# A change to a kernel

A Trainium2 kernel in raw Bass. Each change is traced through the code before it is run; then its result is given, and at the end why.

## The inputs

From the reference program:

~~~python
D_MODEL = 1024
BATCH = 1
SEQ = 256
DEPTH = 1
N_HEADS = 8
QK_NOPE_DIM = 64
QK_ROPE_DIM = 32
V_HEAD_DIM = 64
Q_LORA_RANK = 384
KV_LORA_RANK = 256
ROPE_BASE = 10000.0
Q_BLOCK = 128
QK_DIM = QK_NOPE_DIM + QK_ROPE_DIM
ATTN_WIDTH = N_HEADS * V_HEAD_DIM
CONV_CHANNELS = 512
CONV_KERNEL = 31
N_GROUPS = 4
EXPERTS_PER_GROUP = 8
TOP_K_IN_GROUP = 2
D_EXPERT = 128
EPS = 1e-6
SPLIT_POINTS = tuple(int(v) for v in np.cumsum([Q_LORA_RANK, KV_LORA_RANK, QK_ROPE_DIM, 2 * CONV_CHANNELS]))
IN_COLS = Q_LORA_RANK + KV_LORA_RANK + QK_ROPE_DIM + 2 * CONV_CHANNELS + 2 * D_MODEL
DEPTH_2 = 2
CHUNK = 64
N_MIXERS = 2
GDN_QK_HEADS = 8
GDN_V_HEADS = 16
GDN_HEAD_DIM = 128
GDN_QK_WIDTH = GDN_QK_HEADS * GDN_HEAD_DIM
GDN_V_WIDTH = GDN_V_HEADS * GDN_HEAD_DIM
GDN_CONV_CH = 2 * GDN_QK_WIDTH + GDN_V_WIDTH
GDN_IN_WIDTH = GDN_CONV_CH + GDN_V_WIDTH + 2 * GDN_V_HEADS
CONV_WIDTH = 4
FOX_HEADS = 16
FOX_HEAD_DIM = 64
FOX_WIDTH = FOX_HEADS * FOX_HEAD_DIM
def setup_inputs(seed=0):
    out = dict(first_inputs(seed))
    for name, value in second_inputs(seed + 1).items():
        if name != "x":
            out[name + "_2"] = value
    return out
def setup_inputs(seed=0):
    import zlib
    import numpy as np
    out = dict(_drawn_inputs(seed))
    spreads = {}
    factors = {'ada_b': 3.096,
     'norm1_g': 8.0,
     'norm2_g': 5.966,
     'q_norm_g': 8.0,
     'kv_norm_g': 8.0,
     'conv_b': 8.0,
     'conv_ln_g': 8.0,
     'conv_ln_b': 8.0,
     'router_group_b': 8.0,
     'router_expert_b': 8.0,
     'final_norm_g': 2.706,
     'ada_b_2': 3.192,
     'a_norm_w_2': 3.118,
     'b_qn_w_2': 8.0,
     'b_kn_w_2': 8.0,
     'b_f_bias_2': 27.64}
    for name, (base, spread) in spreads.items():
        noise = np.random.default_rng([zlib.crc32(name.encode()), seed]).standard_normal(out[name].shape)
        drawn = base * np.exp(spread * noise) if base else spread * noise
        out[name] = __import__('jax').numpy.asarray(drawn.astype(out[name].dtype))
    for name, factor in factors.items():
        out[name] = (out[name] * factor).astype(out[name].dtype)
    return out
~~~

## The kernel

This version passes the check below. Parts that the changes do not touch are left out, as marked.

~~~python
from contextlib import ExitStack
import numpy as np
import concourse.bass as bass
from concourse import mybir
F32 = mybir.dt.float32
F32R = mybir.dt.float32r
I32 = mybir.dt.int32
ALU = mybir.AluOpType
ACT = mybir.ActivationFunctionType
AXX = mybir.AxisListType.X
T = 256
D = 1024
# ... lines 13 to 20 left out
CIDX = {n: i * 128 for i, n in enumerate(CONSTS)}
# ... lines 22 to 33 left out
RIDX = {}
# ... lines 35 to 97 left out
    for name, _, rows, cols in chunks():
# ... lines 99 to 102 left out
class Work:
# ... lines 104 to 114 left out
    def put(self, eng, waits, fn, key=None, by=1):
# ... lines 116 to 127 left out
        ws = []
        for k, v in need.items():
            if k == "pe" and eng == "pe":
                continue
            if self.seen[eng].get(k, 0) < v:
                self.seen[eng][k] = v
                ws.append((self.sem[k], v))
        self.count[key] += by
        self.q[eng].append((ws, fn, sem, by))
        return (key, self.count[key])
    def now(self, *engs):
        return [(e, self.count[e]) for e in engs if self.count.get(e)]
    def run(self, eng, e):
        for ws, fn, sem, by in self.q[eng]:
# ... lines 142 to 144 left out
def build_program(nc, ins, out):
    ctx = ExitStack()
    with ctx:
        W = Work(nc, ctx)
# ... lines 149 to 155 left out
        xT = sb("xT", [128, 8, T])
        hT = sb("hT", [128, 8, T])
        adaT = sb("adaT", [128, 48])
        ada2T = sb("ada2T", [128, 48])
        cact = sb("cact", [128, 16])
        modA = sb("modA", [128, 8])
        rstd = sb("rstd", [128, 2, T])
        small = sb("small", [128, 1024])
        tmpb = sb("tmpb", [128, 512])
        tmpc = sb("tmpc", [128, 512])
        sqn = sb("sqn", [128, 512])
        with ExitStack() as part:
            ring = part.enter_context(nc.sbuf_tensor("ring", [128, RING], F32))
        sb("ring_start", [128, LATE])
        xH2 = sb("xH2", [128, 8, T], F32R)
        xL2 = sb("xL2", [128, 8, T], F32R)
        wH2 = sb("wH2", [128, 2, 2048], F32R)
# ... lines 173 to 195 left out
        banks = [ctx.enter_context(nc.psum_tensor(f"bank{i}", [128, 512], F32)) for i in range(8)]
        def C(name, p=128, n=128):
            return cst[0:p, CIDX[name]:CIDX[name] + n]
        def vcol(name, j=0, n=1):
            return vec[:, VIDX[name] + j:VIDX[name] + j + n]
        def tt(eng, o, a, b, op, w):
            return W.put(eng, w, lambda e: e.tensor_tensor(o, a, b, op))
        def stt(o, a, s, b, op0, op1, w):
            return W.put("dve", w, lambda e: e.scalar_tensor_tensor(o, a, s, b, op0, op1))
        def ts(eng, o, a, s1, s2, op0, op1, w):
            if op1 is None:
                return W.put(eng, w, lambda e: e.tensor_scalar(o, a, s1, None, op0))
            return W.put(eng, w, lambda e: e.tensor_scalar(o, a, s1, s2, op0, op1))
        def act(o, a, func, w, scale=1.0, bias=0.0, accum=None):
            if accum is not None:
                return W.put("act", w, lambda e: e.activation(o, a, func, scale=scale, bias=bias, accum_out=accum))
            return W.put("act", w, lambda e: e.activation(o, a, func, scale=scale, bias=bias))
        def cp(eng, o, a, w):
            if eng == "act":
                return W.put("act", w, lambda e: e.activation(o, a, ACT.Copy))
            return W.put(eng, w, lambda e: e.tensor_copy(o, a))
# ... lines 217 to 220 left out
        def mms(lst, w):
            def fn(e):
                last = None
                for o, l, r, s, p in lst:
                    last = e.matmul(o, l, r, start=s, stop=p, skip_group_check=True)
                return last
            return W.put("pe", w, fn)
        def trs(lst, w):
            def fn(e):
                last = None
                for o, a in lst:
                    n = a.shape[0]
                    last = e.transpose(o, a, cst[0:n, CIDX["ident"]:CIDX["ident"] + n])
                return last
            return W.put("pe", w, fn)
        free = [(i, []) for i in range(8)]
        def take():
            i, w = free.pop(0)
            return i, w
        def give(i, *toks):
            free.append((i, list(toks)))
# ... lines 242 to 343 left out
        def root(o, p, scale, w):
            t = act(o, p, ACT.Ln, w, scale=scale, bias=epsc)
            return t, act(o, o, ACT.Exp, [t], scale=-0.5)
        epsc = cst[:, NCONST - 1:NCONST]
        class Stats:
# ... lines 349 to 369 left out
            def run(self, gen, lag=2):
# ... lines 371 to 373 left out
                while self.pend:
                    self.mm()
                assert self.n == 8
        t_sq = [None]
        def modulate(r, A, B, w, wfree, o, wx):
            out_t = []
            for k in range(8):
                t3 = stt(o[:, k, :], xT[:, k, :], A(k), r, ALU.mult, ALU.mult, [w, wfree, wx[k]])
                if B is not None:
# ... lines 383 to 388 stand in the diff
            give(S_.b, t1)
            t_sq[0] = S_.last
            return modulate(rstd[:, 0, :], A, B, [t2, wA], wfree, o, wx)
        def tile_mm(p, lhs, rhs, kt, w, each_k=None):
# ... lines 393 to 397 left out
        def linear(name, kt, rhs, wr, tiles, sink, rows=128, each_k=None):
# ... lines 399 to 420 left out
        def weave(main, *others):
            acc = [0.0] * len(others)
            for n_ in main:
                for i, (g, r) in enumerate(others):
                    acc[i] += r * (1 if n_ is None else n_)
                    while acc[i] >= 1:
                        acc[i] -= 1
                        next(g, None)
        H = lambda k: hT[:, k, :]
        def high(o, x, w):
            return act(o, x, ACT.Copy, w)
        def low(eng, o, x, h, w):
            return tt(eng, o, x, h.bitcast(F32), ALU.subtract, w)
        def three(p, wh_, wl_, xh, xl, start, stop):
            return [(p, wh_, xh, start, False), (p, wl_, xh, False, False), (p, wh_, xl, False, stop)]
        late = [n for n in order[order.index("gqk0a"):] if n not in ("ba", "ff")]
        split, used = {}, {}
        late_w = []
        def splitter():
            for i, name in enumerate(late):
                ap, tl_ = chunk(name, 1)
                split[name] = []
# ... lines 443 to 450 stand in the diff
                    yield
        spg = splitter()
        def ahead(name, n):
            i = late.index(name) + 1
            for _ in range(n):
                if i < len(late) and len(split.get(late[i], ())) < 4:
                    next(spg)
        def parts(name, kt):
            while len(split.get(name, ())) < 4:
                next(spg)
            s_ = late.index(name) % 2
            v = lambda x: x[:, s_, :].rearrange("p (k n) -> p k n", k=kt)
            return v(wH2), v(wL2), split[name]
        def split_x(src, w, engs=("dve", "pool"), at=0):
            out_ = []
            for k in range(src.shape[1]):
                wk = [w[k] if isinstance(w, list) and len(w) == src.shape[1] else w, x_free]
                a = high(xH2[:, at + k, :], src[:, k, :], wk)
# ... lines 469 to 493 stand in the diff
                p = banks[yb[n // 2][0]][:, 256 * (n % 2):256 * (n % 2) + 256]
                c = slice(128 * n, 128 * n + 128)
                lst = []
                for i, k in enumerate(ks):
                    lst += three(p, wh_[:, i, c], wl_[:, i, c], xH2[:, k, :], xL2[:, k, :],
                                 first and i == 0 and n % 2 == 0, last and i == 1)
                t = mms(lst, [ts_, tx_, yb[n // 2][1]])
                if n == 7:
                    used[name] = t
# ... lines 503 to 508 left out
        def staggered(gens, depth=2):
            gens = list(gens)
            live = []
            while gens or live:
                if gens and len(live) < depth:
                    live.append(gens.pop(0))
                for g_ in list(live):
                    try:
                        next(g_)
                    except StopIteration:
                        live.remove(g_)
                        continue
                    yield
                    if gens and len(live) < depth:
                        break
# ... lines 524 to 526 left out
        def partial(name, kts, src, w, yb, first, last, sink=None):
# ... lines 528 to 538 left out
        A = arena
# ... lines 540 to 582 left out
        ta = []
# ... lines 584 to 587 left out
        t1, tr1 = root(rstd[:, 0, :], banks[S1.b][:, 0:T], 1.0 / D, [S1.last, t_cos, t_sin])
        give(S1.b, t1)
        t_sq[0] = S1.last
        each(chain(*[ada1(j, ta) for j in range(4)]))
        close_ada()
        tA = ts("dve", modA[:, :], adaT[:, 8:16], 1.0, None, ALU.add, None, ta)
        tA = tt("dve", modA[:, :], modA[:, :], vcol("norm1_g", 0, 8), ALU.mult, [tA])
        th = modulate(rstd[:, 0, :], lambda k: modA[:, k:k + 1], lambda k: adaT[:, k:k + 1], [tr1, tA, ta], tmk, hT, [t_x] * 8)
# ... lines 596 to 652 left out
        for _ in linear("in0", 8, H, [th], [0, 128, 256, 384], sink_in0):
# ... lines 654 to 661 left out
        b, wb = take()
# ... lines 663 to 672 left out
                def sink(i, p, t, j=j):
                    tg[4 * j + i] = cp("dve" if i % 2 else "act", gat[:, 4 * j + i, :], p, [t, t_lat[0]])
                    return tg[4 * j + i]
# ... lines 676 to 733 left out
        b, wb = take()
        t = mms([(banks[b][0:96, 0:256], C("perm", 96, 96), krp[0:96, :], True, True)], [wb, tl[5], t_cst])
        t1 = tt("dve", sc3[64:96, 0, :], banks[b][64:96, 0:256], sinT, ALU.mult, [t, t_sin])
        give(b, t1)
        t2 = tt("dve", krp[64:96, :], krp[64:96, :], cosT, ALU.mult, [t, t_cos])
# ... lines 739 to 801 left out
        weave(staggered([attention1(h) for h in range(8)]), (gx_, 0.5), (gc_, 0.5))
# ... lines 803 to 808 left out
        b, wb = take()
# ... lines 810 to 815 left out
        t1, t2 = root(rs1, banks[b][:, 0:T], 1.0 / 512, [t])
# ... lines 817 to 836 left out
        tx = {}
        stats = []
        def add_x(col, tg_):
            def sink_at(base):
                def sink(j, p, t):
                    n = base + j
                    tx[n] = stt(xT[:, n, :], p, col(n), xT[:, n, :], ALU.mult, ALU.add, [t, tg_, tx.get(n)])
                    if stats:
                        stats[0].square(n, tx[n])
                    return tx[n]
# ... lines 847 to 849 left out
        w_w = W.now("pe", "dve", "act", "pool")
        tsu, tsd, t_up, t_dn = {}, {}, {}, {}
        def split_up(e):
            ap, tl_ = chunk(f"ex{e}", 1)
            a = high(upH[:, e % 2, :], ap[:, 0, 0:2048], [tl_, t_up.get(e - 2), w_w])
            tsu[e] = [low("pool", upL[:, e % 2, 1024 * i:1024 * i + 1024], ap[:, 0, 1024 * i:1024 * i + 1024],
                          upH[:, e % 2, 1024 * i:1024 * i + 1024], [a]) for i in range(2)]
        def split_down(e):
            ap, tl_ = chunk(f"ex{e}", 1)
            a = high(dnH[:, e % 2, :], ap[:, 0, 2048:3072], [tl_, t_dn.get(e - 2), w_w])
            tsd[e] = low("dve", dnL[:, e % 2, :], ap[:, 0, 2048:3072], dnH[:, e % 2, :], [a])
            done(f"ex{e}", [tsu[e], tsd[e]])
        te = high(eyeR[:, :], C("ident", 32, 32), [t_cst, w_w])
        stats.append(Stats())
        split_up(0)
        stats[0].run(chain(*[linear(f"wout{j}", 8, lambda k: yc[:, k, :], [[y2[i] for i in range(8)]], [0, 128, 256, 384],
# ... lines 866 to 881 stand in the diff
            gh_ = upH[:, e % 2, :].rearrange("p (w k n) -> p w k n", w=2, k=8)
            b, wb = take()
            for w_ in range(2):
                p = banks[b][:, 256 * w_:256 * w_ + 256]
                for k in range(8):
                    t = mms(three(p, gh_[:, w_, k, :], gl_[:, w_, k, :], xH[:, k, :], xL[:, k, :], k == 0, k == 7),
                            [tsu[e][w_], wb, txs[k]])
            t_up[e] = t
            return b, t
        def up_post(e, bt):
            b, t = bt
            s_, h_ = sil[:, e % 2, :], hid[:, e % 2, :]
            t1 = act(s_, banks[b][:, 0:256], ACT.Silu, [t, silr.get(e % 2), wh])
            t2 = tt("dve", s_, s_, banks[b][:, 256:512], ALU.mult, [t1])
# ... lines 896 to 903 left out
            a = high(hidH[:, e % 2, :], h_, [t3, wh])
            thid[e] = low("dve", hidL[:, e % 2, :], h_, hidH[:, e % 2, :], [a])
        def down(e):
            lst = []
            for n in range(8):
                lst += three(banks[yb[n // 2][0]][:, 256 * (n % 2):256 * (n % 2) + 256], dnH[:, e % 2, 128 * n:128 * n + 128],
                             dnL[:, e % 2, 128 * n:128 * n + 128], hidH[:, e % 2, :], hidL[:, e % 2, :],
                             e == 0 and n % 2 == 0, e == 31)
# ... lines 912 to 919 stand in the diff
        lst = [(banks[b][:, 36 * q:36 * q + 36], hT[:, k, 128 * q:128 * q + 128], ap[:, k, :], k == 0, k == 7)
               for q in range(2) for k in range(8)]
# ... lines 922 to 928 stand in the diff
        wR = W.now("act", "pool")
        lg = R[:, 0:72].rearrange("p (q n) -> p q n", q=2)
        tb = tt("dve", lg, banks[b][:, 0:72].rearrange("p (q n) -> p q n", q=2),
                row[:, 0:36].rearrange("p (o n) -> p o n", o=1).broadcast_to([128, 2, 36]), ALU.add, [t, t_row, wR])
        give(b, tb)
        def bc(ap_, n):
            return ap_.rearrange("p (q o) -> p q o", o=1).broadcast_to([128, 2, n])
# ... lines 936 to 949 left out
        t1 = tt("dve", g_d, gl, bc(g_mx, 4), ALU.subtract, [t])
        t1 = act(g_e, g_d, ACT.Exp, [t1])
        t1 = red(g_s, g_e, ALU.add, [t1])
        t1 = rcp(g_v, g_s, [t1])
        t2 = first_max(gl, 4, g_mx, g_oh, g_ix, g_mi, [t])
# ... lines 955 to 984 left out
        b, wb = take()
# ... lines 986 to 994 left out
        ta2, tag = [], []
        gad = chain(*[ada1(j, tag) for j in range(10, 12)], *[ada2(i, ta2) for i in range(12)])
        for _ in range(2):
# ... lines 998 to 1003 left out
        for e in range(3, 32):
            for _ in range(2):
                next(gad, None)
            if e < 31:
                split_up(e + 1)
            up_post(e, up_mm(e))
            down(e - 1)
            split_down(e)
# ... lines 1012 to 1018 stand in the diff
        for n in range(8):
            tx[n] = stt(xT[:, n, :], banks[yb[n // 2][0]][:, 256 * (n % 2):256 * (n % 2) + 256], adaT[:, 40 + n:41 + n],
                        xT[:, n, :], ALU.mult, ALU.add, [t, tag, tx[n]])
            if n % 2:
                give(yb[n // 2][0], tx[n])
            F1.square(n, tx[n])
# ... lines 1025 to 1027 left out
        t = ts("dve", modA[:, :], ada2T[:, 8:16], 1.0, None, ALU.add, None, [ta2, W.now("dve")])
        t = tt("dve", modA[:, :], modA[:, :], vcol("norm_w_2", 0, 8), ALU.mult, [t])
        tA = tt("dve", modA[:, :], modA[:, :], vcol("final_norm_g", 0, 8), ALU.mult, [t])
        wn = W.now("pe", "dve", "act")
        r1_, r2_ = rstd[:, 0, :], rstd[:, 1, :]
        t1, t2 = root(r1_, banks[F1.b][:, 0:T], 1.0 / D, [F1.last, wn])
        t3 = tt("dve", r2_, r1_, r1_, ALU.mult, [t2, wn])
        t3 = tt("dve", r2_, r2_, banks[F1.b][:, 256:512], ALU.mult, [t3])
        give(F1.b, t1, t3)
# ... lines 1037 to 1046 stand in the diff
            return S[:, 32 * i:32 * i + 32]
        def s3_(i):
            return s2(i).rearrange("p (q h) -> p q h", q=2)
        beta, gx, gm, gcs, gcol, egl, beg, bhf = s3_(0), s3_(1), s3_(2), s3_(3), s3_(4), s3_(5), s3_(6), s3_(7)
        glx = S[:, 256:320]
        gcT = S[0:16, 320:576]
        def decays():
# ... lines 1054 to 1060 left out
            t1 = act(beta, ps[:, :, 0:16], ACT.Exp, [t, wS], scale=-1.0)
            t2 = tt("dve", gx, ps[:, :, 16:32], row[:, RIDX["a_dt_bias_2"]:RIDX["a_dt_bias_2"] + 16]
                    .rearrange("p (o n) -> p o n", o=1).broadcast_to([128, 2, 16]), ALU.add, [t, t1, wS])
            give(b, t2)
            t1 = ts("dve", beta, beta, 1.0, None, ALU.add, None, [t1])
            t_beta = rcp(beta, beta, [t1])
# ... lines 1067 to 1086 left out
            t_beg = tt("dve", beg, gcol, beta, ALU.mult, [t8, t_beta])
            t_bhf = ts("dve", bhf, beta, 0.5, None, ALU.mult, None, [t_beta])
# ... lines 1089 to 1099 left out
        vz = A[:, 5120:7168].rearrange("p (k t) -> p k t", k=8)
        vbt = A[:, 8192:9216].rearrange("p (i q n) -> p i q n", i=4, q=2)
        kbg = A[:, 9216:10240].rearrange("p (i q n) -> p i q n", i=4, q=2)
        kdc = A[:, 10240:11264].rearrange("p (i q n) -> p i q n", i=4, q=2)
        qdc = A[:, 11264:12288].rearrange("p (i t) -> p i t", i=4)
        Lh = A[:, 12288:13312].rearrange("p (i q n) -> p i q n", i=4, q=2)
# ... lines 1106 to 1110 left out
        w_g0 = W.now("pe", "dve", "act", "pool")
        last_use = {("qk", -2): w_g0, ("qk", -1): w_g0, "vz": w_g0}
        sqn_free = [None]
        def conv4(dst, p, tile, t, wfree):
            wc = lambda k: vcol("a_conv_w_2", 4 * tile + k)
            a = act(dst, p, ACT.Copy, [t, wfree], scale=wc(3))
            for k in (2, 1, 0):
# ... lines 1118 to 1123 stand in the diff
            def fin(dst, a, key):
# ... lines 1125 to 1132 stand in the diff
                return r
            def sink_qk(j, p, t):
                tile = (2 * g + j) if j < 2 else (8 + 2 * g + j - 2)
                a = conv4(qk[:, j, :], p, tile, t, last_use[("qk", g - 2)])
                fin(qk[:, j, :], a, ("qk", j))
                return a
            def sink_v(j, p, t):
                a = conv4(vz[:, j, :], p, 16 + 4 * g + j, t, last_use["vz"])
                fin(vz[:, j, :], a, ("v", j))
                return a
            def sink_z(j, p, t):
# ... lines 1144 to 1157 stand in the diff
                s_ = 0.5 * float(np.float32(128.0 ** -0.5)) if pair == 0 else 0.5
                sqn_free[0] = stt(v_, v_, s_, sqn[:, :], ALU.mult, ALU.mult, [r2])
                tok["norm"] = tok.get("norm", []) + [sqn_free[0]]
            yield from gv
            yield from linear3(f"gz{g}", txs, sink_z)
            raw[g] = tok
        tok0 = {}
        identb = C("ident").rearrange("p (o n) -> p o n", o=1)
        tog = {}
        def core(g):
            tok = raw[g]
# ... lines 1169 to 1236 stand in the diff
            tQ = mms([(banks[bQ][:, 256 * i + 128 * q:256 * i + 128 * q + 128], qkn[:, i, 128 * q:128 * q + 128],
                       qkn[:, 2 + i, 128 * q:128 * q + 128], True, True) for i in range(2) for q in range(2)], [wQ])
            ta_ = []
            for i in range(4):
                ta_.append(tt("dve", Ein[:, i, :, :], banks[bQ][:, 256 * (i // 2):256 * (i // 2) + 256].rearrange("p (q n) -> p q n", q=2),
# ... lines 1242 to 1244 left out
            A8 = At[:, :, :, :].rearrange("p i q n -> p (i q) n")
            B8 = Bt[:, :, :, :].rearrange("p i q n -> p (i q) n")
            Lt8 = Lt[:, :, :, :].rearrange("p i q n -> p (i q) n")
            aT8 = aT[:, :, :, :].rearrange("p i q n -> p (i q) n")
            mb = lambda n_, k_: C(n_).rearrange("p (o n) -> p o n", o=1).broadcast_to([128, k_, 128])
            tA_, tB_, tLt, taT = [None] * 2, [None] * 2, [None] * 2, [None] * 2
# ... lines 1251 to 1263 stand in the diff
            tWr = [t_, t_]
            for l in range(1, 6):
                tW = [None] * 2
                for half in range(2):
                    b_, wb_ = take()
                    t_ = mms([(banks[b_][:, 128 * i:128 * i + 128], Lt8[:, 4 * half + i, :], A8[:, 4 * half + i, :], True, True)
                              for i in range(4)], [wb_, tA_[half], tLt[half]])
# ... lines 1271 to 1276 stand in the diff
                        b_, wb_ = take()
                        t_ = mms([(banks[b_][:, 128 * i:128 * i + 128], B8[:, 4 * half + i, :], W8[:, 4 * half + i, :], True, True)
                                  for i in range(4)], [wb_, tW[half], tB_[half]])
                        tA_[half] = cp("act", A8[:, 4 * half:4 * half + 4, :], banks[b_][:, :].rearrange("p (i n) -> p i n", i=4), [t_])
                        give(b_, tA_[half])
                    b_, wb_ = take()
                    t_ = mms([(banks[b_][:, 128 * i:128 * i + 128], W8[:, 4 * half + i, :], B8[:, 4 * half + i, :], True, True)
                              for i in range(4)], [wb_, tW[half], tB_[half]])
                    tWr[half] = t_
# ... lines 1286 to 1289 left out
            for half in range(2):
                b_, wb_ = take()
                t_ = trs([(banks[b_][:, 128 * i:128 * i + 128], E8[:, 4 * half + i, :]) for i in range(4)], [wb_, ta_])
# ... lines 1293 to 1299 left out
            for half in range(2):
                b_, wb_ = take()
                t_ = mms([(banks[b_][:, 128 * i:128 * i + 128], B8[:, 4 * half + i, :], vb8[:, 4 * half + i, :], True, True)
# ... lines 1303 to 1305 left out
                b_, wb_ = take()
# ... lines 1307 to 1312 left out
            for c in range(4):
# ... lines 1314 to 1340 left out
                if c % 2 == 1:
                    b_, wb_ = take()
# ... lines 1343 to 1349 left out
                    t_ = mms(lst, [wb_, tv, taT, tqd, tS])
# ... lines 1351 to 1354 left out
                    r1_, r2_ = root(tmpb[:, :], banks[b2_][:, :], 1.0 / 128, [t2_])
                    give(b2_, r1_)
                    o3 = og[:, 4 * g:4 * g + 4, 128 * q:128 * q + 128]
                    t3_ = stt(o3, banks[b_][:, :].rearrange("p (i n) -> p i n", i=4), vcol("a_norm_w_2"),
                              tmpb[:, :].rearrange("p (i n) -> p i n", i=4), ALU.mult, ALU.mult, [r2_, w0])
                    give(b_, t3_)
                    t4_ = stt(o3, o3, 0.5, sz[:, :, 128 * q:128 * q + 128], ALU.mult, ALU.mult, [t3_, tsz])
                    tog[(g, q)] = t4_
                    tog["st"] = [t3_]
                    yield
        weave(project(0), (gd := decays(), 0.7))
# ... lines 1366 to 1372 stand in the diff
        ogk = lambda k: og[:, k, :]
        x_free.extend(W.now("pe"))
        def out_proj(name, src, groups, toks, y_, first, last, sink=None):
            for n_, g in enumerate(groups):
                at_ = 4 * (g % 2)
                if g - 2 in xread:
                    x_free[:] = [xread[g - 2]]
                tt_ = split_x(src[:, 4 * g:4 * g + 4, :], toks(g), at=at_)
                for i in range(2):
                    yield from partial3(f"{name}{2 * g + i}", [at_ + 2 * i, at_ + 2 * i + 1], tt_, y_,
                                        first and n_ == 0 and i == 0, last and g == groups[-1] and i == 1, sink)
                xread[g] = W.now("pe")
        xread = {}
        ogt = lambda g: (tog[(g, 0)], tog[(g, 1)])
        nx = out_proj("ao", og, [0, 1, 2], lambda g: [tog[(g, 0)], tog[(g, 1)]], yo, True, False)
        weave(core(3), (nx, 0.56))
# ... lines 1389 to 1401 stand in the diff
        def forgets():
            ap, tlf = chunk("ff", 8)
            b, wb = take()
            t = mms([(banks[b][:, 16 * q:16 * q + 16], hT[:, k, 128 * q:128 * q + 128], ap[:, k, :], k == 0, k == 7)
                     for q in range(2) for k in range(8)], [tlf, wb, th])
            done("ff", t)
            yield
            t1 = tt("dve", fx, banks[b][:, 0:32].rearrange("p (q h) -> p q h", q=2),
                    row[:, RIDX["b_f_bias_2"]:RIDX["b_f_bias_2"] + 16].rearrange("p (o n) -> p o n", o=1).broadcast_to([128, 2, 16]),
                    ALU.add, [t, wF])
            give(b, t1)
            t2 = stt(fm, fx, -1.0, fx, ALU.mult, ALU.min, [t1])
            t2 = act(fm, fm, ACT.Exp, [t2])
            t2 = act(fm, fm, ACT.Ln, [t2], bias=1.0)
            t2 = stt(fx, fx, 0.0, fm, ALU.min, ALU.subtract, [t2])
# ... lines 1417 to 1445 left out
        thz = A[:, 15360:15872]
        w_f0 = W.now("pe", "act", "pool", "dve")
        ftok = {}
        def fproj(g):
            X = fsets[g % 2]
            wf = ftok.get(("end", g - 2), w_f0)
            tk = {}
# ... lines 1453 to 1459 stand in the diff
            for pair in range(2):
                v2_ = X["qk"][:, 2 * pair:2 * pair + 2, :].rearrange("p k t -> p (k t)")
                s2__ = X["sq"][:, 2 * pair:2 * pair + 2, :].rearrange("p k t -> p (k t)")
                r2__ = X["rs"][:, 2 * pair:2 * pair + 2, :].rearrange("p k t -> p (k t)")
                a = act(s2__, v2_, ACT.Square, [tk[2 * pair], tk[2 * pair + 1], wf])
                next(gv, None)
                yield
                b, t = stat(lambda i, s2__=s2__: s2__, 1, 512, [a], lhs=C("blk1"))
                r1, r2 = root(r2__, banks[b][:, :], 1.0 / 64, [t, wf])
# ... lines 1469 to 1477 left out
        def fvz(g, X, tk, wf):
            wh_, wl_, ts_ = parts(f"fvz{g}a", 8)
# ... lines 1480 to 1494 left out
            wh_, wl_, ts_ = parts(f"fvz{g}b", 8)
            b, wb = take()
            for j in range(2):
                c = slice(128 * j, 128 * j + 128)
                lst = []
                for k in range(8):
                    lst += three(banks[b][:, 256 * j:256 * j + 256], wh_[:, k, c], wl_[:, k, c], xH2[:, k, :], xL2[:, k, :],
                                 k == 0, k == 7)
                t = mms(lst, [ts_, wb])
                if j:
                    used[f"fvz{g}b"] = t
                ahead(f"fvz{g}b", 2)
# ... lines 1507 to 1515 stand in the diff
        def fhead(h):
            g, i = h // 4, h % 4
            X, tk = fsets[g % 2], ftok[g]
            if True:
                h, n = 4 * g + i, (4 * g + i) % 2
                hist = lambda key, d=2: ftok.get((key, h - d))
                r0 = 64 * (i % 2)
                qt, kt_ = X["qk"][r0:r0 + 64, i // 2, :], X["qk"][r0:r0 + 64, 2 + i // 2, :]
# ... lines 1524 to 1569 left out
        weave(fproj(0), (gd := forgets(), 0.7))
        each(gd)
        yo = None
        for g in range(4):
            if g < 3:
                nx = fproj(g + 1)
            else:
                yo = [take() for _ in range(4)]
                x_free[:] = W.now("pe")
# ... lines 1579 to 1585 stand in the diff
        stats.append(Stats(None, 4096, W.now("pe", "dve", "act", "pool")))
        stats[0].run(out_proj("bo", fo, [1], fot, yo, False, True, s3__(0)))
        tf = norm_mod(stats.pop(), lambda k: vcol("final_norm_w_2", k), None, [tx[k] for k in range(8)], [t_vec],
                      W.now("pe", "pool", "dve", "act"), o=hT)
        to = W.put("sp", [tf], lambda e: e.dma_start(out, hT[:, :, :]), key="out", by=16)
        block = ctx.enter_context(nc.Block())
        @block.sync
        def _(e):
# ... lines 1594 to 1596 left out
        def _(e):
            W.run("pe", e)
        @block.scalar
        def _(e):
            W.run("act", e)
        @block.vector
        def _(e):
            W.run("dve", e)
        @block.gpsimd
        def _(e):
# ... lines 1607 to 1663 left out
        dst = wts[off:off + 128 * k].reshape(128, k)
# ... lines 1665 to 1691 left out
~~~

## The check

Each version is built for the chip and then run in the instruction-level simulator with its race detector on. The run must end, and the outputs must be finite and agree with the reference within bounds. A version can fail by a data race, a semaphore race, a deadlock, NaN or inf, wrong values, a read of memory that it has not written, or a refusal by the build. The simulator fills memory that was never written with NaN and refuses most reads of bytes that still belong to an earlier tile.

## Change 1, to the kernel above

~~~diff
--- before.py
+++ after.py
@@ -383,6 +383,20 @@
                     t3 = act(o[:, k, :], o[:, k, :], ACT.Identity, [t3], bias=B(k))
                 out_t.append(t3)
             return out_t
+        def modulate2(r, A, B, w, wfree, wx, oh, ol, wo):
+            out_h, out_x = [], []
+            for k in range(8):
+                y = stt(hT[:, k, :], xT[:, k, :], A(k), r, ALU.mult, ALU.mult, [w, wfree, wx[k]])
+                a = act(oh[:, k, :], hT[:, k, :], ACT.Identity, [y, wo], bias=B(k))
+                l = stt(ol[:, k, :], hT[:, k, :], B(k), oh[:, k, :].bitcast(F32), ALU.add, ALU.subtract, [a, wo])
+                out_x.append(l)
+                out_h.append(ts("pool", hT[:, k, :], hT[:, k, :], B(k), None, ALU.add, None, [l]))
+            return out_h, out_x
+        def norm_mod2(S_, A, B, wx, wA, wfree, oh, ol, wo):
+            t1, t2 = root(rstd[:, 0, :], banks[S_.b][:, 0:T], 1.0 / D, [S_.last, wfree])
+            give(S_.b, t1)
+            t_sq[0] = S_.last
+            return modulate2(rstd[:, 0, :], A, B, [t2, wA], wfree, wx, oh, ol, wo)
         def norm_mod(S_, A, B, wx, wA, wfree, o=None):
             o = hT if o is None else o
             t1, t2 = root(rstd[:, 0, :], banks[S_.b][:, 0:T], 1.0 / D, [S_.last, wfree])
@@ -443,8 +457,11 @@
                 w = [used[late[i - 2]]] if i >= 2 else late_w
                 for q in range(4):
                     c = slice(512 * q, 512 * q + 512)
-                    a = high(wH2[:, i % 2, c], ap[:, 0, c], [tl_, w])
-                    eng = "dve" if name[0] in "fb" and q == 3 else "pool"
+                    if name[0] in "fab" and q == 0:
+                        a = cp("dve", wH2[:, i % 2, c], ap[:, 0, c], [tl_, w])
+                    else:
+                        a = high(wH2[:, i % 2, c], ap[:, 0, c], [tl_, w])
+                    eng = "dve" if (q == 3 and name[0] == "f") or (q % 2 and name[0] in "ab") or (q == 3 and i < 2) else "pool"
                     split[name].append(low(eng, wL2[:, i % 2, c], ap[:, 0, c], wH2[:, i % 2, c], [a]))
                     if q == 3:
                         done(name, list(split[name]))
@@ -469,25 +486,42 @@
                 out_.append(low(engs[k % 2], xL2[:, at + k, :], src[:, k, :], xH2[:, at + k, :], [a]))
             return out_
         x_free = []
-        def linear3(base, tx_, sink):
-            for h_ in range(2):
-                name = base + "ab"[h_]
+        def linear3(base, tx_, sink, first=False):
+            if first:
+                ws = [parts(base + x, 8) for x in "ab"]
+                bs = [take() for _ in range(4)]
+                for k in range(8):
+                    for j in range(4):
+                        wh_, wl_, ts_ = ws[j // 2]
+                        c = slice(128 * (j % 2), 128 * (j % 2) + 128)
+                        t = mms(three(banks[bs[j][0]][:, 0:256], wh_[:, k, c], wl_[:, k, c], xH2[:, k, :], xL2[:, k, :],
+                                      k == 0, k == 7), [ts_[k // 2], bs[j][1], tx_[k]])
+                    if k % 2:
+                        yield
+                used[base + "a"] = used[base + "b"] = t
+                ahead(base + "b", 4)
+                for j in range(4):
+                    give(bs[j][0], sink(j, banks[bs[j][0]][:, 0:256], t), t)
+                    if j % 2:
+                        yield
+                return
+            for j in range(4):
+                name = base + "ab"[j // 2]
                 wh_, wl_, ts_ = parts(name, 8)
+                c = slice(128 * (j % 2), 128 * (j % 2) + 128)
                 b, wb = take()
-                for s in range(2):
-                    c = slice(128 * s, 128 * s + 128)
-                    p = banks[b][:, 256 * s:256 * s + 256]
-                    for k in range(8):
-                        t = mms(three(p, wh_[:, k, c], wl_[:, k, c], xH2[:, k, :], xL2[:, k, :], k == 0, k == 7),
-                                [ts_[k // 2], wb, tx_[k]])
-                    if s:
-                        used[name] = t
-                    ahead(name, 2)
-                    yield
-                a = t
-                for s in range(2):
-                    a = sink(2 * h_ + s, banks[b][:, 256 * s:256 * s + 256], [t, a])
-                give(b, a, t)
+                p = banks[b][:, 0:256]
+                for k in range(8):
+                    t = mms(three(p, wh_[:, k, c], wl_[:, k, c], xH2[:, k, :], xL2[:, k, :], k == 0, k == 7),
+                            [ts_[k // 2], wb, tx_[k]])
+                    if k == 3:
+                        ahead(name, 1)
+                        yield
+                if j % 2:
+                    used[name] = t
+                ahead(name, 1)
+                give(b, sink(j, p, t), t)
+                yield
         def partial3(name, ks, tx_, yb, first, last, sink=None):
             wh_, wl_, ts_ = parts(name, 2)
             for n in range(8):
@@ -866,16 +900,13 @@
                                     s1(4 * j)) for j in range(2)]))
         t = ts("dve", modA[:, :], adaT[:, 32:40], 1.0, None, ALU.add, None, [ta, th])
         tA = tt("dve", modA[:, :], modA[:, :], vcol("norm2_g", 0, 8), ALU.mult, [t])
-        th = norm_mod(stats.pop(), lambda k: modA[:, k:k + 1], lambda k: adaT[:, 24 + k:25 + k], [tx[k] for k in range(8)],
-                      [tA, ta], W.now("pe", "pool"))
+        split_up(1)
+        th, txs = norm_mod2(stats.pop(), lambda k: modA[:, k:k + 1], lambda k: adaT[:, 24 + k:25 + k],
+                            [tx[k] for k in range(8)], [tA, ta], W.now("pe", "pool"), xH, xL, W.now("pe"))
         hid = A[:, 2048:2560].rearrange("p (k t) -> p k t", k=2)
         sil = A[:, 2560:3072].rearrange("p (k t) -> p k t", k=2)
         cT = small[0:32, 768:1024]
         wh = W.now("pe", "dve", "act", "pool")
-        txs = []
-        for k in range(8):
-            a = high(xH[:, k, :], hT[:, k, :], [th[k], w_w])
-            txs.append(low("dve" if k % 2 else "pool", xL[:, k, :], hT[:, k, :], xH[:, k, :], [a]))
         hidr, silr, thid, tcTs = {}, {}, {}, []
         def up_mm(e, each_k=None):
             gl_ = upL[:, e % 2, :].rearrange("p (w k n) -> p w k n", w=2, k=8)
@@ -912,8 +943,15 @@
             t = mms(lst, [thid[e], tsd[e], [w for _, w in yb] if e == 0 else None])
             hidr[e % 2] = t_dn[e] = t
             return t
-        split_up(1)
-        pend = {0: up_mm(0)}
+        bs = [take() for _ in range(2)]
+        for k in range(8):
+            for e in range(2):
+                for w_ in range(2):
+                    sl = slice(1024 * w_ + 128 * k, 1024 * w_ + 128 * k + 128)
+                    t = mms(three(banks[bs[e][0]][:, 256 * w_:256 * w_ + 256], upH[:, e, sl], upL[:, e, sl], xH[:, k, :],
+                                  xL[:, k, :], k == 0 and w_ == 0, k == 7), [tsu[e], bs[e][1], txs[k]])
+                t_up[e] = t
+        pend = {e: (bs[e][0], t) for e in range(2)}
         split_down(0)
         ap, tlr = chunk("rt", 8)
         b, wb = take()
@@ -922,7 +960,6 @@
         t = mms(lst, [tlr, wb, th])
         done("rt", t)
         split_up(2)
-        pend[1] = up_mm(1)
         split_down(1)
         pend[2] = up_mm(2)
         R = small
@@ -1012,7 +1049,7 @@
         each(gad)
         close_ada()
         late_w += [released[m] for m in order[order.index("gqk0a") - 12:order.index("gqk0a")]]
-        for _ in range(4):
+        for _ in range(8):
             next(spg)
         t = down(31)
         F1 = Stats(lambda k: vcol("final_norm_g", k))
@@ -1037,10 +1074,9 @@
         t_sq[0] = F1.last
         t4, t5 = root(r2_, r2_, 1.0 / D, [t3])
         t6 = tt("dve", r2_, r2_, r1_, ALU.mult, [t5])
-        th = modulate(r2_, lambda k: modA[:, k:k + 1], lambda k: ada2T[:, k:k + 1], [t6, tA, ta2], wn, hT,
-                      [tx[k] for k in range(8)])
+        th, txs = modulate2(r2_, lambda k: modA[:, k:k + 1], lambda k: ada2T[:, k:k + 1], [t6, tA, ta2], wn,
+                            [tx[k] for k in range(8)], xH2, xL2, late_w)
         tx = dict(enumerate(modulate(r1_, lambda k: vcol("final_norm_g", k), None, [t2], th, xT, [tx[k] for k in range(8)])))
-        txs = split_x(hT, th, engs=("dve", "pool"))
         S = small
         wS = W.now("pe", "act", "pool", "dve")
         def s2(i):
@@ -1118,6 +1154,10 @@
                 s = 3 - k
                 a = stt(dst[:, s:256], p[:, 0:256 - s], wc(k), dst[:, s:256], ALU.mult, ALU.add, [a])
             return a
+        def sigmoid(o, x, w):
+            t = act(o, x, ACT.Exp, w, scale=-1.0)
+            t = act(o, o, ACT.Ln, [t], bias=1.0)
+            return act(o, o, ACT.Exp, [t], scale=-1.0)
         def project(g):
             tok = {}
             qk = qks[g % 2]
@@ -1125,8 +1165,8 @@
                 i = tok.setdefault("count", 0)
                 tok["count"] += 1
                 tb_ = tmpc[:, 256 * (i % 2):256 * (i % 2) + 256]
-                th_ = act(tb_, dst, ACT.Tanh, [a, tok.get(("f", i - 2)), tok0.get(i % 2)], scale=0.5)
-                r = stt(dst, tb_, 1.0, dst, ALU.add, ALU.mult, [th_])
+                th_ = sigmoid(tb_, dst, [a, tok.get(("f", i - 2)), tok0.get(i % 2)])
+                r = stt(dst, tb_, 2.0, dst, ALU.mult, ALU.mult, [th_])
                 tok[("f", i)] = r
                 tok0[i % 2] = r
                 tok[key] = r
@@ -1144,14 +1184,15 @@
                 a = cp("act", vz[:, 4 + j, :], p, [t, last_use["vz"]])
                 fin(vz[:, 4 + j, :], a, ("z", j))
                 return a
-            yield from linear3(f"gqk{g}", txs, sink_qk)
+            yield from linear3(f"gqk{g}", txs, sink_qk, first=g == 0)
             gv = linear3(f"gv{g}", txs, sink_v)
             next(gv)
             for pair in range(2):
                 v_ = qk[:, 2 * pair:2 * pair + 2, :].rearrange("p k t -> p (k t)")
                 a = act(sqn[:, :], v_, ACT.Square, [tok[("qk", 2 * pair)], tok[("qk", 2 * pair + 1)], sqn_free[0]])
-                next(gv)
-                yield
+                for _ in range(2):
+                    next(gv)
+                    yield
                 b_, t_ = stat(lambda i: sqn[:, :], 1, 512, [a])
                 r1, r2 = root(sqn[:, :], banks[b_][:, 0:512], 0.25, [t_])
                 give(b_, r1)
@@ -1169,68 +1210,78 @@
             t_beta, t_glx, t_egl, t_beg, t_bhf, t_gcT, t_gc = (dec[k_] for k_ in ("beta", "glx", "egl", "beg", "bhf", "gcT", "gc"))
             w0 = W.now("pe", "dve", "act", "pool")
             qkn, tn_ = qks[g % 2], tok["norm"]
-            b_, wb_ = take()
-            tk = trs([(banks[b_][:, 256 * i + 128 * q:256 * i + 128 * q + 128], qkn[:, 2 + i, 128 * q:128 * q + 128])
-                      for i in range(2) for q in range(2)], [wb_, tn_])
-            kv4 = banks[b_][:, :].rearrange("p (i q n) -> p i q n", i=2, q=2)
-            tks = []
-            for i in range(4):
-                h = 4 * g + i
-                for q in range(2):
-                    a1 = ts("dve", kbg[:, i, q, :], kv4[:, i // 2, q, :], beg[:, q, h:h + 1], None, ALU.mult, None, [tk, t_beg, w0])
-                    a2 = ts("dve", kdc[:, i, q, :], kv4[:, i // 2, q, :], egl[:, q, h:h + 1], None, ALU.mult, None, [tk, t_egl, w0])
-                tks += [a1, a2]
-            give(b_, tks)
-            yield
-            tvb = []
-            for half in range(2):
+            tks, tvb = [], []
+            def token_major():
                 b_, wb_ = take()
-                t_ = trs([(banks[b_][:, 256 * i + 128 * q:256 * i + 128 * q + 128], vz[:, 2 * half + i, 128 * q:128 * q + 128])
-                          for i in range(2) for q in range(2)], [wb_, tok[("v", 2 * half)], tok[("v", 2 * half + 1)]])
-                v4 = banks[b_][:, :].rearrange("p (i q n) -> p i q n", i=2, q=2)
-                a = []
-                for i in range(2):
-                    h = 4 * g + 2 * half + i
+                tk = trs([(banks[b_][:, 256 * i + 128 * q:256 * i + 128 * q + 128], qkn[:, 2 + i, 128 * q:128 * q + 128])
+                          for i in range(2) for q in range(2)], [wb_, tn_])
+                kv4 = banks[b_][:, :].rearrange("p (i q n) -> p i q n", i=2, q=2)
+                mine = []
+                for i in range(4):
+                    h = 4 * g + i
                     for q in range(2):
-                        a.append(act(vbt[:, 2 * half + i, q, :], v4[:, i, q, :], ACT.Copy, [t_, t_bhf, w0], scale=bhf[:, q, h:h + 1]))
-                give(b_, a)
-                tvb += a
-                yield
+                        mine.append(ts("dve", kbg[:, i, q, :], kv4[:, i // 2, q, :], beg[:, q, h:h + 1], None, ALU.mult, None,
+                                       [tk, t_beg, w0]))
+                        mine.append(act(kdc[:, i, q, :], kv4[:, i // 2, q, :], ACT.Copy, [tk, t_egl, w0],
+                                        scale=egl[:, q, h:h + 1]))
+                    if i == 3:
+                        give(b_, list(mine))
+                    yield
+                tks.extend(mine)
+                for half in range(2):
+                    b_, wb_ = take()
+                    t_ = trs([(banks[b_][:, 256 * i + 128 * q:256 * i + 128 * q + 128], vz[:, 2 * half + i, 128 * q:128 * q + 128])
+                              for i in range(2) for q in range(2)], [wb_, tok[("v", 2 * half)], tok[("v", 2 * half + 1)]])
+                    v4 = banks[b_][:, :].rearrange("p (i q n) -> p i q n", i=2, q=2)
+                    a = []
+                    for i in range(2):
+                        h = 4 * g + 2 * half + i
+                        for q in range(2):
+                            a.append(act(vbt[:, 2 * half + i, q, :], v4[:, i, q, :], ACT.Copy, [t_, t_bhf, w0], scale=bhf[:, q, h:h + 1]))
+                    give(b_, a)
+                    tvb.extend(a)
+                    if half == 1:
+                        last_use["vz"] = [tsz, t_]
+                    yield
+                return
+            tmaj = token_major()
             tsz = cp("pool", sz[:, :, :], vz[:, 4:8, :], [[tok[("z", j)] for j in range(4)], w0])
-            last_use["vz"] = [tsz, W.now("pe")]
+            last_use.pop("vz", None)
             tE, tqd = [], []
             for half in range(2):
                 b_, wb_ = take()
                 t_ = mms([(banks[b_][:, 256 * i:256 * i + 256], C("ident", 16, 128)[:, h:h + 1].broadcast_to([16, 128]),
                            gcT, True, True) for i, h in enumerate((4 * g + 2 * half, 4 * g + 2 * half + 1))], [wb_, t_gcT])
-                a = act(tmpb[:, :], banks[b_][:, :], ACT.Exp, [t_, w0, tn_, tqd])
-                for i in range(2):
-                    tqd.append(tt("pool", qdc[:, 2 * half + i, :], qkn[:, half, :], tmpb[:, 256 * i:256 * i + 256],
-                                  ALU.mult, [a, tn_, w0]))
                 e_ = tt("dve", Ein[:, 2 * half:2 * half + 2, :, :].rearrange("p i q n -> p (i q) n"),
                         banks[b_][:, :].rearrange("p (i n) -> p i n", i=4),
-                        C("big").rearrange("p (o n) -> p o n", o=1).broadcast_to([128, 4, 128]), ALU.add, [a, tn_])
-                give(b_, e_)
+                        C("big").rearrange("p (o n) -> p o n", o=1).broadcast_to([128, 4, 128]), ALU.add, [t_, tn_, w0])
                 for i in range(2):
                     for q in range(2):
                         h = 4 * g + 2 * half + i
                         v_ = Ein[:, 2 * half + i, q, :]
                         tE.append(act(v_, v_, ACT.Exp, [e_, t_gc], scale=-1.0, bias=gcs[:, q, h:h + 1]))
+                a = act(tmpb[:, :], banks[b_][:, :], ACT.Exp, [t_, w0, tn_, tqd])
+                for i in range(2):
+                    tqd.append(tt("pool", qdc[:, 2 * half + i, :], qkn[:, half, :], tmpb[:, 256 * i:256 * i + 256],
+                                  ALU.mult, [a, tn_, w0]))
+                give(b_, e_, a)
                 yield
             bG, wG = take()
             tG = mms([(banks[bG][:, 256 * i + 128 * q:256 * i + 128 * q + 128], qkn[:, 2 + i, 128 * q:128 * q + 128],
                        qkn[:, 2 + i, 128 * q:128 * q + 128], True, True) for i in range(2) for q in range(2)], [wG, tn_])
             G4 = banks[bG][:, :].rearrange("p (i q n) -> p i q n", i=2, q=2)
-            tL = []
+            tL, tLi = [], []
+            L8 = Lh[:, :, :, :].rearrange("p i q n -> p (i q) n")
             for i in range(4):
                 for q in range(2):
                     tL.append(stt(Lh[:, i, q, :], G4[:, i // 2, q, :], beta[:, q, 4 * g + i:4 * g + i + 1], Ein[:, i, q, :],
-                                  ALU.mult, ALU.mult, [tG, tE, t_beta, w0]))
+                                  ALU.mult, ALU.mult, [tG, tE[4 * (i // 2):4 * (i // 2) + 4], t_beta, w0]))
+                if i % 2:
+                    j = i // 2
+                    tLi.append(tt("dve", L8[:, 4 * j:4 * j + 4, :], L8[:, 4 * j:4 * j + 4, :], identb.broadcast_to([128, 4, 128]),
+                                  ALU.add, [tL]))
             give(bG, tL)
-            L8 = Lh[:, :, :, :].rearrange("p i q n -> p (i q) n")
             E8 = Ein[:, :, :, :].rearrange("p i q n -> p (i q) n")
-            tLi = [tt("dve", L8[:, 4 * i:4 * i + 4, :], L8[:, 4 * i:4 * i + 4, :], identb.broadcast_to([128, 4, 128]), ALU.add, [tL])
-                   for i in range(2)]
             tEi = tt("pool", E8, E8, identb.broadcast_to([128, 8, 128]), ALU.add, [tL])
             yield
             bQ, wQ = take()
@@ -1251,13 +1302,13 @@
             for half in range(2):
                 r = slice(4 * half, 4 * half + 4)
                 b_, wb_ = take()
-                t_ = trs([(banks[b_][:, 128 * i:128 * i + 128], L8[:, 4 * half + i, :]) for i in range(4)], [wb_, tLi])
+                t_ = trs([(banks[b_][:, 128 * i:128 * i + 128], L8[:, 4 * half + i, :]) for i in range(4)], [wb_, tLi[half]])
                 P4 = banks[b_][:, :].rearrange("p (i n) -> p i n", i=4)
                 c_ = cp("act", Lt8[:, r, :], P4, [t_, w0])
                 tB_[half] = tt("dve", B8[:, r, :], P4, mb("m0T", 4), ALU.mult, [c_, w0])
                 give(b_, tB_[half])
                 tLt[half] = c_
-                tA_[half] = tt("dve", A8[:, r, :], L8[:, r, :], mb("m0", 4), ALU.mult, [tLi, w0])
+                tA_[half] = tt("dve", A8[:, r, :], L8[:, r, :], mb("m0", 4), ALU.mult, [tLi[half], w0])
                 yield
             tX = [t_] * 2
             W8 = L8
@@ -1271,6 +1322,7 @@
                     tW[half] = tt("dve", W8[:, 4 * half:4 * half + 4, :], banks[b_][:, :].rearrange("p (i n) -> p i n", i=4),
                                   mb(f"m{l}", 4), ALU.mult, [t_, tWr[half], tA_[half]])
                     give(b_, tW[half])
+                    next(tmaj, None)
                     yield
                 for half in range(2):
                     if l < 5:
@@ -1366,7 +1418,7 @@
         each(gd)
         for g in range(3):
             nx = project(g + 1)
-            weave(core(g), (nx, 0.29))
+            weave(core(g), (nx, 0.55))
             each(nx)
         s2_ = add_x(lambda n: ada2T[:, 16 + n:17 + n], ta2)
         yo = [take() for _ in range(4)]
@@ -1389,13 +1441,12 @@
         each(nx)
         stats.append(Stats(None, 5120, W.now("pe", "dve", "act", "pool")))
         stats[0].run(out_proj("ao", og, [3], lambda g: [tog[(g, 0)], tog[(g, 1)]], yo, False, True, s2_(0)))
+        parts("fqk0b", 8)
         ta3 = ta2
         t = ts("dve", modA[:, :], ada2T[:, 32:40], 1.0, None, ALU.add, None, [ta3, W.now("dve")])
         tA = tt("dve", modA[:, :], modA[:, :], vcol("norm_w_2", 8, 8), ALU.mult, [t])
-        th = norm_mod(stats.pop(), lambda k: modA[:, k:k + 1], lambda k: ada2T[:, 24 + k:25 + k], [tx[k] for k in range(8)],
-                      [tA, ta3], W.now("pe", "pool", "dve", "act"))
-        x_free[:] = W.now("pe")
-        txs = split_x(hT, th)
+        th, txs = norm_mod2(stats.pop(), lambda k: modA[:, k:k + 1], lambda k: ada2T[:, 24 + k:25 + k],
+                            [tx[k] for k in range(8)], [tA, ta3], W.now("pe", "pool", "dve", "act"), xH2, xL2, W.now("pe"))
         wF = W.now("pe", "act", "pool", "dve")
         fx, fm, cum = s3_(0), s3_(1), s3_(2)
         ncT = S[0:16, 320:576]
@@ -1453,7 +1504,7 @@
             def sink(j, p, t):
                 tk[j] = cp("act" if j % 2 else "dve", X["qk"][:, j, :], p, [t, wf])
                 return tk[j]
-            yield from linear3(f"fqk{g}", txs, sink)
+            yield from linear3(f"fqk{g}", txs, sink, first=g == 0)
             gv = fvz(g, X, tk, wf)
             next(gv)
             tn = []
@@ -1507,9 +1558,9 @@
                 yield
             tz1 = cp("act", X["z"][:, :, :].rearrange("p k t -> p (k t)"), banks[b][:, :], [t, wf])
             give(b, tz1)
-            tz2 = act(thz, X["z"][:, :, :].rearrange("p k t -> p (k t)"), ACT.Tanh, [tz1, ftok.get("thz"), wf], scale=0.5)
-            tk["z"] = stt(X["z"][:, :, :].rearrange("p k t -> p (k t)"), thz, 1.0, X["z"][:, :, :].rearrange("p k t -> p (k t)"),
-                          ALU.add, ALU.mult, [tz2])
+            tz2 = sigmoid(thz, X["z"][:, :, :].rearrange("p k t -> p (k t)"), [tz1, ftok.get("thz"), wf])
+            tk["z"] = stt(X["z"][:, :, :].rearrange("p k t -> p (k t)"), thz, 2.0, X["z"][:, :, :].rearrange("p k t -> p (k t)"),
+                          ALU.mult, ALU.mult, [tz2])
             ftok["thz"] = tk["z"]
             yield
         fs = S[:, 576:640]
@@ -1579,7 +1630,7 @@
                 xread.clear()
                 fot = lambda g_: [ftok[("o", h)] for h in range(8 * g_, 8 * g_ + 8)]
                 nx = out_proj("bo", fo, [0], fot, yo, True, False)
-            weave(staggered([fhead(4 * g + i) for i in range(4)]), (nx, 0.6))
+            weave(staggered([fhead(4 * g + i) for i in range(4)]), (nx, 0.9))
             ftok[("end", g)] = W.now("pe", "act", "pool", "dve")
             each(nx)
         s3__ = add_x(lambda n: ada2T[:, 40 + n:41 + n], ta3)
~~~

### Trace

1. The hunks in order.
 - `modulate2`/`norm_mod2`: new; touch `hT`, the high and low x splits, `rstd` and the stats bank.
 - `splitter`: some `wH2` quarters move to the dve, and more `wL2` quarters too.
 - `linear3`: one bank per tile, plus a `first` form with four banks.
 - Norm 2 now uses `norm_mod2`, and `split_up(1)` moves up.
 - Experts 0 and 1 are multiplied together in two banks.
 - Eight `next(spg)` instead of four.
 - GDN norm: `modulate2` with `late_w`.
 - `sigmoid` replaces Tanh in `fin` and `fvz`.
 - `project`: two `next(gv)` per pair.
 - `core`: `token_major` generator, `kdc` on act, `e_`/`a` reordered, finer `tE`/`tLi` waits, `last_use["vz"]` popped and set late.
 - Weave rates 0.55 and 0.9; `parts("fqk0b", 8)` early; `norm_mod2` before FoX.

2. `modulate2`. Is the in-place chain on `hT` ordered? `y` (dve) writes; `a` (act) waits `[y, wo]`; `l` (dve) waits `[a, wo]`; the pool add waits `[l]`. Every reader of the unbiased value precedes the pool write. All operands are in SBUF, so the pool is legal. Consumers of `hT` (the router) wait `th`, the pool tokens; matmuls on the splits wait `txs`, the dve tokens. Closed.

3. Norm 2 dropped `w_w` for `xH`, passing only `W.now("pe")`. Can an older arena access still be live? `split_up(0)` earlier put `high(upH..., [tl_, ..., w_w])` on the act queue, so the act engine has already waited for all of `w_w` before `a`; `l` waits `a`. Closed by that line.

4. Splitter. `cp("dve", wH2...)` and its `low` wait through `[a]`. Eight steps split i = 0 and 1, both with `late_w`, which is filled just before. For i = 2, `used["gqk0a"]` is needed: the `first` form sets both `used` entries before `ahead(base + "b", 4)`. In the ordinary form, `ahead(name, 1)` runs twice for each j, four times per chunk, and asks only for `used` of the chunk before `name`. `parts("fqk0b", 8)` comes after the last `ao` partial has set its `used`. No missing key. Pieces of 512 columns hold two k of 256, matching `ts_[k // 2]`.

5. Joint up product. `start` is `k == 0 and w_ == 0`, then w_ = 1, k = 0 goes without start. The Trainium skill's PSUM page says the first start clears the bits of the whole bank, so the second half overwrites at its first matmul and accumulates after. k = 3 accumulates in both halves; k = 7 ends them. `sl` = 1024*w_ + 128*k matches the `(w k n)` view. `pend` keeps the last token, a PE token that covers both banks. Closed.

6. Sigmoid. exp(-x), ln(1+e), exp(-ln) gives the logistic; `tb*2*x` equals `(tanh(x/2)+1)*x`. Overflow needs x below about -88, and these projections follow RMS norms, so it is unlikely. Each in-place act waits the one before.

7. `last_use.pop("vz", None)` against `sink_v`, which indexes `last_use["vz"]`. Does `project(g+1)` reach it first? Its `linear3` for qk yields eight times; the ninth `next` runs `next(gv)` and then the pair's `next(gv)`, which calls `sink_v(0)`. At 0.55 the ninth step comes after core yield 17. `token_major` sets the key on its sixth step. Core yields: two for `tE`, one after `tEi`, perhaps one in the omitted lines, two in the `m0` loop, then at most four per level if the omitted lines yield too. The sixth step is l = 3, half 1, before yield 16 at the latest under that reading. It closes narrowly, with part of the count in lines left out.

8. Late transposes of `qkn` and `vz`. May project(g+1) or (g+2) overwrite them? `conv4` first waits `t`, a matmul queued on the PE after those transposes, and the TensorE page says matmuls complete in program order. `tsz`, the pool's read, is in `last_use["vz"]`. Closed.

9. `Ein` and `tmpb`. `e_` (dve) and `a` (act) both read `banks[b_]`, and `e_` no longer waits `a`. Do they overlap? On the act queue the four Exps on `Ein`, which wait `[e_, t_gc]`, precede `a`; ScalarE's queue is strict FIFO, so `a` starts after `e_` is done. `give(b_, e_, a)` covers both. Closed.

10. `token_major`, first trip, i = 0, q = 0. The transposes fill one bank, token `tk`. Then
 `ts("dve", kbg[:, i, q, :], kv4[:, i // 2, q, :], ..., [tk, t_beg, w0])` and
 `act(kdc[:, i, q, :], kv4[:, i // 2, q, :], ACT.Copy, [tk, t_egl, w0], scale=...)`.
 Both read the same bank, all 128 partitions. Is there any edge between them? The dve one waits PE `tk`, `beg` and `w0`; the act one waits PE `tk`, `egl` and `w0`. Neither names the other's token, and `t_beg`, `t_egl` and `w0` are old. Nothing between them on either queue waits for the partner: for q = 1 and i = 1, 2, 3 the waits are the same. Before the change both scalings were on the dve, so one engine read the bank.

11. Can this pair be harmless because both are reads? The PSUM page says that ScalarE-read with VectorE-read on one bank and quadrant raises the collision, and that colliding readers mostly get wrong data. The kernel orders such readers on purpose: in `decays`, `t2` waits `t1` though its data do not need it; in the `m0` loop `tB_` waits `c_`; the old `e_` waited `a`; the old `linear3` passed `[t, a]` to the second sink. The new pair lacks exactly this edge.

12. The remaining places. `tE[4*(i//2):...]` holds the four tokens of that half; `tLi[half]` follows `tL`, which includes them. New `linear3` sinks have one tile per bank, so alternating dve/act in the FoX sink shares no bank. Vbt scalings are all on act. At norm 2 the banks come to two for the joint product, one for the router and one for `pend[2]`, the same number as before.

13. Weighing. Steps 2 to 9 close, step 7 with some dependence on omitted lines. Step 10 stays open: from core(0) on, both engines are released by the same `tk` and read one bank with no order. The doubt is whether the detector counts two reads as a bank conflict; the kernel's own serialising waits suggest it does. The forecast is a PSUM bank conflict on the `kbg`/`kdc` bank.

Verdict before the run: it fails with a data race (chance of passing: 33 in 100).

### Result

The version failed with a data race.

~~~text
PsumBankConflict: PSUM bank conflict (core 0): Activation READ(bank0) and the earlier DVE READ(bank0) both use PSUM bank 0, partitions 0-31, and nothing orders them: the earlier instruction is DVE instruction #803 and engine Activation is only synchronized with DVE instructions through #798.
Prior Instruction I-10981 : DVE TensorScalarPtr out=[dt.float32@arena_set+9344:[[17408, 128], [1, 128]]] in=[dt.float32@bank0_set+128:[[512, 128], [1, 128]], dt.float32@small_set+208:[[1024, 128], [1, 1]]] op0=AluOpType.mult reverse0=False op1=AluOpType.bypass reverse1=False apply_transpose=False is_tensor_scalar_addr=False is_scalar_tensor_tensor=False is_tensor_tensor_scan=False negate_second_output=False  update:S[s_dve]++1
Current Instruction I-8333 : ACT Activation wait:S[s_pe]>=910 out=[dt.float32@arena_set+10240:[[17408, 128], [1, 128]]] in=[dt.float32@bank0_set:[[512, 128], [1, 128]], 0, dt.float32@small_set+160:[[1024, 128], [1, 1]], 0] func=ActivationFunctionType.Copy  update:S[s_act]++1
~~~

## Trying a fix

Step 10 found it. DVE #803 is the `kbg` scaling for i = 0, q = 1 (arena 9216 + 128, bank0+128). The Activation read is `kdc`, q = 0 (arena 10240), waiting only `s_pe` >= 910. The repair needs edges both ways, since the next `kbg` read must also follow `kdc`.

~~~diff
--- before.py
+++ after.py
@@ -1222,6 +1222,6 @@
                     for q in range(2):
                         mine.append(ts("dve", kbg[:, i, q, :], kv4[:, i // 2, q, :], beg[:, q, h:h + 1], None, ALU.mult, None,
-                                       [tk, t_beg, w0]))
-                        mine.append(act(kdc[:, i, q, :], kv4[:, i // 2, q, :], ACT.Copy, [tk, t_egl, w0],
+                                       [tk, t_beg, w0, mine]))
+                        mine.append(act(kdc[:, i, q, :], kv4[:, i // 2, q, :], ACT.Copy, [tk, t_egl, w0, mine],
                                         scale=egl[:, q, h:h + 1]))
                     if i == 3:
~~~

`mine` holds every earlier scaling's token, so each `kdc` read waits the `kbg` read before it and each later `kbg` read waits the last `kdc`. All waits name instructions already queued, so no cycle arises, and the yields, banks and `last_use` timing stay as they were. The remaining risk is a fault later in the run that this one hid, in the reordered `core`, the FoX part or lines left out. Chance of passing: 80 in 100.

The patched version passed the check.

The run confirms that the `kbg`/`kdc` conflict is gone and that no later fault was hidden behind it in the simulator; the patched version was not run on a chip. The patch cures the fault: through `mine` the two engines take turns on the bank, and `kdc` stays on ScalarE as the change wanted. It gives up any overlap of the two engines' reads. Waits on an engine's own tokens add nothing needed across engines.

## Why change 1 failed

The rule is the PSUM page's, and the message agrees: two engines on one bank and quadrant must be ordered, reads against reads included. Before the change both scalings ran on VectorE, so one engine's queue kept these reads apart. The page measured the error and mostly wrong data for ScalarE and VectorE reads that overlap, so the results on a chip can be wrong too. This kernel was not run on one.

The trace in hindsight. Step 10 decided it, down to group 0 and i = 0; the reported VectorE partner is the q = 1 scaling, which that step's "for q = 1 and i = 1, 2, 3 the waits are the same" covers. The doubt in step 13, whether two reads count as a conflict, is settled by the message: they do. The patched version still has the `last_use` pop, the joint up product, the changed splitter and the sigmoid, so for these inputs the simulator accepts them. Step 7 rested partly on yields in left-out lines, and step 6 on a guess about the range of x. Step 9's FIFO argument holds: the patched version passes with `a` still not waiting for `e_` by name.

To carry over. When an access to PSUM is moved from one engine to another, check that every two accesses by different engines to the same bank and 32-partition quadrant are ordered, by a wait or through a chain of waits and queue order, even where both only read.
